# A change to a kernel

A Trainium2 kernel in raw Bass. Each change is traced through the code before it is run; then its result is given, and at the end why.

## The inputs

From the reference program:

~~~python
D_MODEL = 1024
BATCH = 1
SEQ = 256
DEPTH = 2
D_MIX = D_MODEL
HG_HEADS = 4
HG_DK = 64
HG_DV = 64
HG_QK = HG_HEADS * HG_DK
HG_W = HG_HEADS * HG_DV
GD_HEADS = 4
GD_DK = 128
GD_DV = 128
GD_QK = GD_HEADS * GD_DK
GD_W = GD_HEADS * GD_DV
RG_W = D_MIX - HG_W - GD_W
RG_BLOCKS = 4
RG_BD = RG_W // RG_BLOCKS
RG_C = 8.0
CONV_W = 4
D_FF = 2816
CHUNK = 64
EPS = 1e-6
SPLIT_SIZES = (HG_QK, HG_QK, HG_W, HG_W, GD_QK, GD_QK, GD_W, GD_W, GD_HEADS, GD_HEADS, RG_W, RG_W)
SPLIT_POINTS = tuple(int(p) for p in np.cumsum(SPLIT_SIZES)[:-1])
N_IN = int(sum(SPLIT_SIZES))
DEPTH_2 = 1
PLE_DIM = 256
RET_HEADS = 4
RET_QK_DIM = 256
RET_V_DIM = 512
RET_CHUNK = 128
RET_ROPE_BASE = 10000.0
DIL_GROUPS = ((128, 1), (512, 4), (2048, 16))
DIL_SLOTS = 8
DIL_HEAD_DIM = 64
DIL_BLOCK = 128
ROPE_THETA = 500000.0
ROPE_DIM = DIL_HEAD_DIM // 4
D_FF_2 = 4 * D_MODEL
RET_QK_W = RET_HEADS * RET_QK_DIM
RET_V_W = RET_HEADS * RET_V_DIM
DIL_HEADS = len(DIL_GROUPS) * DIL_SLOTS
def setup_inputs(seed=0):
    out = dict(first_inputs(seed))
    for name, value in second_inputs(seed + 1).items():
        if name != "x":
            out[name + "_2"] = value
    return out
def setup_inputs(seed=0):
    import zlib
    import numpy as np
    out = dict(_drawn_inputs(seed))
    spreads = {}
    factors = {'hg_norm_w': 4.696,
     'gd_norm_w': 3.373,
     'rg_br': 6.645,
     'rg_bi': 4.56,
     'norm_ffn2': 3.65,
     'b_gate_2': 8.0,
     'g_post_mix_2': 4.082,
     'g_pre_mlp_2': 12.963,
     'g_post_mlp_2': 19.656,
     'g_pre_ple_2': 33.549,
     'b_ple_gate_2': 64.0,
     'g_post_ple_2': 25.806}
    for name, (base, spread) in spreads.items():
        noise = np.random.default_rng([zlib.crc32(name.encode()), seed]).standard_normal(out[name].shape)
        drawn = base * np.exp(spread * noise) if base else spread * noise
        out[name] = jnp.asarray(drawn.astype(out[name].dtype))
    for name, factor in factors.items():
        out[name] = (out[name] * factor).astype(out[name].dtype)
    return out
~~~

## The kernel

This version passes the check below. Parts that the changes do not touch are left out, as marked.

~~~python
from contextlib import ExitStack
import numpy as np
import concourse.bass as bass
from concourse import mybir
ALU = mybir.AluOpType
ACT = mybir.ActivationFunctionType
AX = mybir.AxisListType
F32 = mybir.dt.float32
F32R = mybir.dt.float32r
I32 = mybir.dt.int32
P = 128
T = 256
NT = T // P
D = 1024
KD = D // P
DEPTH = 2
D_FF = 2816
PC = 256
PANEL = KD * PC
EPS = 1e-6
LEVELS = [64, 32, 16, 8, 4, 2, 1]
HG_H, HG_D = 4, 64
GD_H, GD_D = 4, 128
HP = P // 2
GATES0 = 4 * 256 + 4 * 512
RGX0 = GATES0 + 2 * GD_H
RET_H, RET_QK, RET_V = 4, 256, 512
# ... lines 28 to 34 stand in the diff
        ("g_post_ple_2", 8), ("b_gate_2", 16), ("b_ple_gate_2", 8), ("hg_lb", 4), ("hg_norm_w", 2),
        ("gd_norm_w", 2), ("gd_conv_w", 96), ("rg_conv_w", 16), ("rg_conv_b", 4), ("rg_br", 4),
# ... lines 37 to 89 left out
def build(nc, ap, out, stop_at=None):
    ctx = ExitStack()
    with ctx:
        def sb(name, shape, dt=F32):
            return ctx.enter_context(nc.sbuf_tensor(name, shape, dt))
        sems = {}
        def sem(name):
            if name not in sems:
                sems[name] = ctx.enter_context(nc.semaphore(name))
            return sems[name]
        raw = sb("raw", [P, RAW_SLOTS, PANEL])
        w_hi = sb("w_hi", [P, SPLIT_SLOTS, PANEL], F32R)
        w_lo = sb("w_lo", [P, SPLIT_SLOTS, PANEL], F32R)
# ... lines 103 to 107 left out
        u32 = sb("u32", [P, KD, T])
# ... lines 109 to 116 left out
        small = sb("small", [P, 160])
        bias = sb("bias", [P, 2])
        one_row = sb("one_row", [P, P])
        p32 = sb("p32", [P, 2, T])
        arena = sb("arena", [P, 17450])
        acc = ctx.enter_context(nc.psum_tensor("acc", [P, KD * T], F32))
        colb = ctx.enter_context(nc.psum_tensor("colb", [P, 3, 2 * T], F32))
        aux = ctx.enter_context(nc.psum_tensor("aux", [P, 2 * T], F32))
        bank = [acc[:, 512 * i:512 * i + 512] for i in range(4)]
        tail_c = {}
        def tail(l):
            return [colb[:, (tail_c[l] + i) % 3, :] for i in (2, 0, 1)] + [aux[:, :]]
        def c(name, i=0, n=1, rows=P):
            o = COL_AT[name] + i
            return cols[0:rows, o:o + n]
# ... lines 132 to 136 left out
        def view(at, *shape):
            n = int(np.prod(shape))
            v = arena[:, at:at + n]
            if len(shape) == 2:
                v = v.rearrange("p (a b) -> p a b", b=shape[1])
            if len(shape) == 3:
                v = v.rearrange("p (a b c) -> p a b c", b=shape[1], c=shape[2])
            return v
# ... lines 145 to 152 left out
        lt, sc = view(A0, 2, 4 * P), view(A0 + 1024, 2, 4 * P)
# ... lines 154 to 156 left out
        eq, xt, xx = view(A1, 4, P), view(A1 + 512, 2, 4 * P), view(A1 + 1536, 2, 2, 4 * HP)
        yl, rbeta = view(A1 + 2560, 2, 4 * HP), view(A1 + 2560, 4, T)
        dt_, vn = view(A1 + 3584, 2, 4 * P), view(A1 + 3584, 2, 4 * P)
        rr, vs = view(A1 + 1536, 4, P), view(A1 + 2048, 4, P)
        st, tmp = view(A1 + 2560, 4, P), view(A1 + 3072, 4, P)
        grs = lt.rearrange("p a (b t) -> p (a b) t", t=T)
        A2 = A1 + 4608
        hf, hq, hgate = view(A2, 2, T), view(A2 + 512, 2, T), view(A2 + 1024, 2, T)
# ... lines 165 to 171 stand in the diff
        rt, rrcp, rsq = view(A3 + 1536, 2, T), view(A3 + 2048, 2, T), view(A3 + 2560, 2, T)
# ... lines 173 to 175 left out
        hg_scores = [colb[:, 0, :], colb[:, 1, :], colb[:, 2, :], aux[:, :]]
# ... lines 177 to 183 stand in the diff
        halves = [slice(0, HP), slice(HP, P)]
# ... lines 185 to 219 left out
        schedule, panels, ops = [], [], []
# ... lines 221 to 227 left out
        def panel(src, kt, ncols, kind, xop, ready, **more):
            nonlocal n_col, n_act, n_dve, n_row
            r = dict(p=len(panels), src=src, kt=kt, nc=ncols, kind=kind, xop=xop, ready=ready, **more)
            if kind != "row" and early[0]:
                n_scaled[0] += 1
                r.update(xop=g_op(early[1]["ops"]), ready=[], gained=count["fill"] if early[0] == EARLY else None, scaled=n_scaled[0],
                         norm=count["norm"], fill=early[1], half=EARLY - early[0])
                early[0] -= 1
                fresh[0] = True
            elif kind != "row":
                r["fresh"], fresh[0] = fresh[0], False
            if kind != "row":
                r["c"] = n_col
                n_col += 1
                if r["by"] == "act":
                    n_act += 1
                    r["n"] = n_act
                else:
                    n_dve += 1
                    r["n"] = n_dve
                bank_users.append((r["by"], r["n"]))
            else:
                n_row += 1
            panels.append(r)
            schedule.append(("panel", r))
            return r
# ... lines 254 to 279 left out
        def step(name, **more):
            schedule.append((name, dict(panel=len(panels), nx=count["x"], op=len(ops), **more)))
        def g_op(n_ops):
            def get(kk):
                return tuple(gained_chunk(t, n_ops, kk // 2)[:, kk % 2, :] for t in (op_hi, op_lo))
# ... lines 285 to 313 left out
        def op_tiles(r):
            def get(kk):
                s = r["r"] % OP_SLOTS
                return op_hi[:, s, T * kk:T * kk + T], op_lo[:, s, T * kk:T * kk + T]
# ... lines 318 to 324 stand in the diff
                get = op_tiles(r)
            else:
                ready = base[0]
# ... lines 328 to 336 stand in the diff
            todo = None
            for i in range(n):
                g = panel(kpn(gate)[:, :, i * PC:(i + 1) * PC], KD, PC, "A", u_op, [("u_ready", 4 * f)],
                          by="act", evac=("silu_h", len(ops)))
# ... lines 341 to 354 left out
            row_gemm_panel(down, n - 1, todo, n == 1, True)
            x_update("half")
        def mixer(l):
# ... lines 358 to 365 stand in the diff
                step("op_lo", r=r)
                return r
# ... lines 368 to 382 left out
            cp(2560, PC, "A", ("silu", z[:, 0:2, :]))
# ... lines 384 to 404 stand in the diff
                for half in range(2):
# ... lines 406 to 408 left out
                    if half == 0:
# ... lines 410 to 429 stand in the diff
            if stop_at == "ffn1":
# ... lines 431 to 445 left out
            def cp(c0, kind, evac):
                return panel(w[:, :, c0:c0 + PC], KD, PC, kind, u_op, ready, by="act", evac=evac)["n"]
# ... lines 448 to 565 left out
        for i, (what, r) in enumerate(schedule):
# ... lines 567 to 569 left out
        def split_view(t, r):
            return t[:, r["p"] % SPLIT_SLOTS, 0:r["kt"] * r["nc"]]
# ... lines 572 to 578 left out
                eng.wait_ge(sem("panel_used"), r["panel"])
# ... lines 580 to 617 left out
                        sp.wait_ge(sem("w_lo_ready"), p - RAW_SLOTS + 1)
# ... lines 619 to 624 left out
        def _(pool):
            chain = [0]
            tt, ts = pool.tensor_tensor, pool.tensor_scalar
            def link(ins):
                chain[0] += 1
                ins.then_inc(sem("pool_chain"), 1)
                pool.wait_ge(sem("pool_chain"), chain[0])
# ... lines 632 to 640 left out
                pool.wait_ge(sem("rg_rcp"), l + 1)
# ... lines 642 to 660 left out
                pool.wait_ge(sem("act_evac"), r["evac"])
# ... lines 662 to 687 left out
            for what, r in schedule:
                if what in run:
                    run[what](r)
        @block.tensor
# ... lines 692 to 697 stand in the diff
                for name, v in r["ready"]:
                    if name not in late:
                        pe.wait_ge(sem(name), v)
                ready = dict(r["ready"])
                u_ready, op_ready = ready.get("u_ready"), ready.get("op_ready")
# ... lines 703 to 705 left out
                wh = split_view(w_hi, r).rearrange("p (k n) -> p k n", k=r["kt"])
                wl = split_view(w_lo, r).rearrange("p (k n) -> p k n", k=r["kt"])
                if r["kind"] == "row" and r["last"]:
                    pe.wait_ge(sem("w_lo_ready"), p + 1)
                    if op_ready:
                        pe.wait_ge(sem("op_ready"), op_ready)
                    for b in range(4):
                        for kk in range(r["kt"]):
                            xh, xl = r["xop"](kk)
                            for m in (2 * b, 2 * b + 1):
# ... lines 716 to 718 left out
                                last = mm(o, wl[:, kk, m_], xh, False, kk == r["kt"] - 1)
                        if b < 3:
                            last.then_inc(sem("acc_bank"), 1)
# ... lines 722 to 737 stand in the diff
                    for i, o in enumerate([colb[:, (r["c"] + i) % 3, :] for i in range(3)] + [aux[:, :]]):
# ... lines 739 to 742 left out
                        for m in range(2):
                            for kk in range(2):
                                xh, xl = r["xop"](kk)
# ... lines 746 to 750 left out
                elif r["kind"] == "W":
                    for ms in ((0, 1),) if r["half"] == 0 else ((0,), (1,)):
                        for part in range(3):
                            if part == 2:
                                pe.wait_ge(sem("w_lo_ready"), p + 1)
# ... lines 756 to 769 left out
                            pe.wait_ge(sem("w_lo_ready"), p + 1)
# ... lines 771 to 783 left out
                last.then_inc(sem("panel_used"), 1)
# ... lines 785 to 810 left out
                last.then_inc(sem("gd_ss"), 1)
# ... lines 812 to 821 left out
                last.then_inc(sem("rg_gates"), 1)
# ... lines 823 to 825 left out
                pe.wait_ge(sem("rg_gates_read"), l + 1)
# ... lines 827 to 831 left out
            def gd_scores(r):
# ... lines 833 to 840 left out
                last.then_inc(sem("gd_scores"), 1)
            def gd_x0(r):
                l = r["l"]
                for j in range(NT):
                    pe.wait_ge(sem("gd_x"), 2 * l + j + 1)
                    for h in range(GD_H):
                        for b in halves:
                            at = slice(HP * h, HP * h + HP)
                            last = mm(bank[j][b, at], xx[b, j, 1, at], ident[b, b])
                    last.then_inc(sem("gd_x0"), 1)
            def gd_y(r):
# ... lines 852 to 857 stand in the diff
                            for b in halves:
                                last = mm(bank[2 + j][b, at], ltc[b, j, at], xx[b, j, 0, at])
                        else:
                            last = mm(bank[2 + j][halves[1], at], lto[halves[0], j, at], xx[halves[0], j, 0, at])
                    last.then_inc(sem("gd_y"), 1)
            def gd_z(r):
# ... lines 864 to 880 left out
                    last.then_inc(sem("gd_z"), 1)
# ... lines 882 to 884 left out
                    pe.wait_ge(sem("act_evac"), r["evac"])
# ... lines 886 to 908 left out
            def hg_out(r):
# ... lines 910 to 920 left out
                for n in range(3):
                    if n:
                        pe.wait_ge(sem("gd_tok"), 3 * l + n)
                    else:
                        pe.wait_ge(sem("gd_solved"), 2 * l + 2)
                    for h in range(GD_H):
# ... lines 927 to 932 stand in the diff
                def new_values(j, b):
                    pe.wait_ge(sem("gd_r"), 2 * l + j + 1)
                    for h in range(GD_H):
                        last = mm(tail(l)[b][:, hs[h]], xt[:, j, hs[h]], rr[:, h, :])
                    last.then_inc(sem("gd_vn"), 1)
                new_values(0, 2)
                pe.wait_ge(sem("hg_sq"), l + 1)
                mm(tail(l)[1], head_ones, sq[:, 0:2, :].rearrange("p a b -> p (a b)")).then_inc(sem("hg_sum"), 1)
                pe.wait_ge(sem("gd_vs"), l + 1)
                for h in range(GD_H):
                    last = mm(tail(l)[0][:, hs[h]], ktok[:, h, :], vs[:, h, :])
                last.then_inc(sem("gd_state"), 1)
                pe.wait_ge(sem("gd_state_copied"), l + 1)
                for h in range(GD_H):
# ... lines 947 to 958 stand in the diff
# ... lines 959 to 963 left out
            def ret_scores(r):
                h = r["h"]
                if h == 0:
                    pe.wait_ge(sem("roped"), 2)
                    pe.wait_ge(sem("act_evac"), r["evac"])
# ... lines 969 to 1004 left out
                pe.wait_ge(sem("act_evac"), r["evac"])
# ... lines 1006 to 1067 left out
        def _(act):
            chain = [0]
            def link(ins):
                chain[0] += 1
                ins.then_inc(sem("act_chain"), 1)
                act.wait_ge(sem("act_chain"), chain[0])
# ... lines 1074 to 1077 left out
                    act.wait_ge(sem("panel_used"), p - SPLIT_SLOTS + 1)
# ... lines 1079 to 1081 left out
            def split_hi_to(p):
                while n_hi[0] <= min(p, n_panels - 1):
                    split_hi(panels[n_hi[0]])
                    n_hi[0] += 1
# ... lines 1086 to 1100 left out
                        act.wait_ge(sem("panel_used"), r["p"] + 1)
# ... lines 1102 to 1116 left out
                            act.wait_ge(sem("panel_used"), r["p"] + 1)
# ... lines 1118 to 1125 left out
                    act.wait_ge(sem("panel_used"), r["p"] + 1)
# ... lines 1127 to 1148 left out
                ins.then_inc(sem("act_evac"), 1)
            def ln_exp_tables():
                act.preload_act_table_set("natural_log_exp_and_others")
# ... lines 1152 to 1164 left out
                        act.wait_ge(sem("panel_used"), r["panel"])
# ... lines 1166 to 1215 left out
                    act.wait_ge(sem("panel_used"), ops[r["r"] - OP_SLOTS]["panel"] + 1)
# ... lines 1217 to 1233 left out
                act.wait_ge(sem("gd_conv"), 2 * (6 * l + i + 1))
# ... lines 1235 to 1239 left out
            def gd_ss(r):
                l = r["l"]
                ln_exp_tables()
                act.wait_ge(sem("gd_ss"), l + 1)
                flat = sq[:, :, :].rearrange("p a b -> p (a b)")
                act.activation(flat, acc[:, :], ACT.Ln, bias=bias_eps).then_inc(sem("gd_ss_read"), 1)
                act.wait_ge(sem("gd_ss_read"), l + 1)
                act.activation(flat[:, 0:1024], flat[:, 0:1024], ACT.Exp, scale=-0.5, bias=bias_lndk)
                act.activation(flat[:, 1024:2048], flat[:, 1024:2048], ACT.Exp, scale=-0.5).then_inc(sem("gd_rn"), 1)
            def rg_gates(r):
                l = r["l"]
                act.wait_ge(sem("rg_gates"), l + 1)
                for g in range(2):
                    for t in range(2):
                        ins = act.activation(r_ig[:, 2 * g + t, :], bank[g][:, T * t:T * t + T], ACT.Sigmoid,
                                             bias=c(("rg_br", "rg_bi")[g], 2 * l + t))
                ins.then_inc(sem("rg_gates_read"), 1)
                act.wait_ge(sem("rg_gates_read"), l + 1)
# ... lines 1258 to 1281 stand in the diff
                act.activation(de[:, n % 4, :], de[:, n % 4, :], ACT.Exp).then_inc(sem("hg_e"), 1)
            def gd_reset(l, j):
                yl4 = yl[:, j, :].rearrange("p (h t) -> p h t", t=HP)
                act.activation(yl4, bc(k("half_ident", 0, HP), 1, 4), ACT.Copy).then_inc(sem("gd_reset"), 1)
            def gd_x0(r):
                l = r["l"]
                for j in range(NT):
                    act.wait_ge(sem("gd_x0"), 2 * l + j + 1)
                    act.activation(xx[:, j, 0, :], bank[j][:, 0:4 * HP], ACT.Copy).then_inc(sem("gd_xx"), 1)
                for j in range(NT):
                    gd_reset(l, j)
            def gd_y(r):
                l, i = r["l"], r["i"]
                if i == 6:
                    b = halves[1]
                    for j in range(NT):
                        act.wait_ge(sem("gd_y"), 12 * l + 10 + j + 1)
# ... lines 1299 to 1302 left out
                    act.wait_ge(sem("gd_z"), 12 * l + 2 * (i - 1) + j + 1)
# ... lines 1304 to 1327 left out
                    act.activation(dst, aux[:, :], ACT.Copy).then_inc(sem("gd_tok"), 1)
# ... lines 1329 to 1344 left out
                        .then_inc(sem("gd_orstd"), 1)
# ... lines 1346 to 1356 left out
                    act.wait_ge(sem("op_ready"), r["op"] - 2)
# ... lines 1358 to 1373 left out
            def dil(r):
                def weights(a):
                    act.wait_ge(sem("dil_max"), a + 1)
                    d = ds_[a % 4]
                    for j in range(NT):
                        at, n = (0, 3 * P) if j == 0 else (3 * P, 6 * P)
                        ins = act.activation(d[:, at:at + n], d[:, at:at + n], ACT.Exp,
                                             bias=dneg[:, 2 * a + j:2 * a + j + 1],
# ... lines 1382 to 1389 left out
                for p in range(DIL_S // 2):
                    weights(2 * p)
                    weights(2 * p + 1)
                    turned(2 * p)
# ... lines 1394 to 1404 stand in the diff
        @block.vector
        def _(dve):
            chain = [0]
            def link(ins):
                chain[0] += 1
                ins.then_inc(sem("dve_chain"), 1)
                dve.wait_ge(sem("dve_chain"), chain[0])
            normed = [0]
            tt, ts, stt = dve.tensor_tensor, dve.tensor_scalar, dve.scalar_tensor_tensor
            def split_lo(r):
                p = r["p"]
                dve.wait_ge(sem("w_hi_ready"), p + 1)
                tt(split_view(w_lo, r), raw[:, p % RAW_SLOTS, 0:r["kt"] * r["nc"]],
                   split_view(w_hi, r).bitcast(F32), ALU.subtract).then_inc(sem("w_lo_ready"), 1)
            n_lo = [0]
            def split_lo_to(p):
                while n_lo[0] <= min(p, n_panels - 1) and not panels[n_lo[0]].get("gained"):
# ... lines 1422 to 1428 stand in the diff
                if r["kind"] in ("row", "W", "P"):
                    return
                src = colb[:, r["c"] % 3, :]
                if r.get("scaled"):
                    dve.wait_ge(sem("rstd_ready"), r["norm"])
                if r.get("scaled") or r["by"] == "dve":
                    dve.wait_ge(sem("panel_used"), r["p"] + 1)
                if r.get("scaled"):
                    s = src[:, 0:T * max(r["nc"] // P, 1)].rearrange("p (a t) -> p a t", t=T)
                    tt(s, s, bc(rstd[:, :], 1, r["nc"] // P), ALU.mult).then_inc(sem("scaled"), 1)
                    split_lo_to(r["p"] + 2)
                if r["by"] != "dve":
                    return
                if r.get("scaled"):
                    dve.wait_ge(sem("scaled"), r["scaled"])
                what = r["evac"]
                if what[0] == "h":
                    n = what[1]
                    dve.wait_ge(sem("act_evac"), what[2])
                    if n >= 2:
                        dve.wait_ge(sem("op_hi_ready"), n - 1)
                        dve.wait_ge(sem("op_ready"), n - 1)
                    tt(hid[:, n % 2, :], act_t[:, n % 2, :], src, ALU.mult).then_inc(sem("dve_evac"), 1)
                else:
                    dve.tensor_copy(what[1], src[0:what[3], 0:T]).then_inc(sem("dve_evac"), 1)
                    dve.wait_ge(sem("dve_evac"), r["n"])
            def relu2(r):
                dve.wait_ge(sem("act_evac"), r["evac"])
                n = r["r"]
                dve.wait_ge(sem("op_hi_ready"), n - 1)
                dve.wait_ge(sem("op_ready"), n - 1)
# ... lines 1460 to 1467 left out
                tt(op_lo[:, s, :], src, op_hi[:, s, :].bitcast(F32), ALU.subtract).then_inc(sem("op_ready"), 1)
# ... lines 1469 to 1490 left out
                dve.wait_ge(sem("panel_used"), r["panel"])
# ... lines 1492 to 1603 left out
            def rg_conv(r):
                l = r["l"]
                dve.wait_ge(sem("act_evac"), r["evac"])
                conv("rg_xc", xc, rg_in, lambda tap, t: c("rg_conv_w", 8 * l + 2 * tap + t), range(4), lambda t: c("rg_conv_b", 2 * l + t))
            def gd_conv(r):
                l, i = r["l"], r["i"]
                dve.wait_ge(sem("act_evac"), r["evac"])
                conv("gd_conv", qkv[:, 2 * i:2 * i + 2, :], gd_in[:, 2 * i:2 * i + 2, :],
                     lambda tap, t: c("gd_conv_w", 48 * l + 12 * tap + 2 * i + t), range(3))
            def gd_ss(r):
                l = r["l"]
# ... lines 1615 to 1625 stand in the diff
                for t in range(2):
# ... lines 1627 to 1633 stand in the diff
                dve.wait_ge(sem("gd_qk"), l + 1)
                link(tt(eq, qkv[:, 0:4, P:T], eq, ALU.mult))
                dve.tensor_copy(dlast, dt_[:, 0, :].rearrange("p (h t) -> p h t", t=P)[:, :, P - 1])
                dve.wait_ge(sem("gd_scores"), l + 1)
                for j in range(NT):
                    link(tt(lt[:, j, :], bank[j], dt_[:, j, :], ALU.mult))
                    rb = rbeta[:, :, P * j:P * j + P]
# ... lines 1641 to 1654 stand in the diff
                    if i < 6:
                        dve.wait_ge(sem("gd_y"), 12 * l + 2 * (i - 1) + j + 1)
                        dve.wait_ge(sem("gd_reset"), 10 * l + 2 * (i - 1) + j + 1)
# ... lines 1658 to 1678 stand in the diff
                l, i = r["l"], r["n"]
# ... lines 1680 to 1686 left out
                tt(dv[:, :, 0, :], mid, cv[:, :, 0, :], ALU.subtract).then_inc(sem("hg_de"), 1)
            def hg_products(l, i):
                n = ([P] + LEVELS)[i]
                dve.wait_ge(sem("hg_e"), 8 * l + i + 1)
                dv = de[:, i % 4, :].rearrange("p (b two n) -> p b two n", two=2, n=n)
                tt(dv[:, :, 1, :], dv[:, :, 1, :], by_block(hq, n)[:, :, 1, :], ALU.mult)
                tt(dv[:, :, 0, :], dv[:, :, 0, :], by_block(hk, n)[:, :, 0, :], ALU.mult).then_inc(sem("hg_qk"), 1)
            def hg_collect(l, n):
# ... lines 1695 to 1706 left out
                if n == 8:
                    link(ins)
                    v = [t[halves[1]].rearrange("p a b t -> p (a b) t") for t in (hat, hatc)]
                    ins = dve.tensor_copy(v[0][:, :, HP:P], v[1])
                ins.then_inc(sem("hg_copied"), 1)
# ... lines 1712 to 1719 stand in the diff
                    hg_collect(l, n - 1)
            def hg_out(r):
                l = r["l"]
                hg_collect(l, 8)
# ... lines 1724 to 1761 stand in the diff
                    dve.wait_ge(sem("dec_loaded"), 16)
# ... lines 1763 to 1771 left out
            def ya_(r):
                dve.wait_ge(sem("panel_used"), r["panel"])
                dve.tensor_copy(ya.rearrange("p a b -> p (a b)"), acc[:, :]).then_inc(sem("ya_ready"), 1)
# ... lines 1775 to 1778 left out
                dve.wait_ge(sem("act_evac"), r["evac"])
# ... lines 1780 to 1832 left out
                dve.wait_ge(sem("act_evac"), r["evac"])
# ... lines 1834 to 1836 left out
                dve.wait_ge(sem("panel_used"), r["panel"])
# ... lines 1838 to 1840 left out
            def mixed(r):
                i = r["i"]
                s = slice(2 * i, 2 * i + 2)
                dve.wait_ge(sem("act_evac"), r["evac"])
# ... lines 1845 to 1847 left out
                if i < 2:
                    dve.wait_ge(sem("op_hi_ready"), r["dil_op"])
                    dve.wait_ge(sem("op_ready"), r["dil_op"])
                tt(u32[:, s, :], yb[:, s, :], ya[:, s, :], ALU.add).then_inc(sem("mixed_ready"), 1)
            def ple(r):
                dve.wait_ge(sem("act_evac"), r["evac"])
                for b in range(4):
                    g = gate_t[:, 2 * b:2 * b + 2, :].rearrange("p a b -> p (a b)")
                    tt(g, g, ple_e[:, 2 * b:2 * b + 2, :].rearrange("p a b -> p (a b)"), ALU.mult)\
# ... lines 1857 to 1863 stand in the diff
                   "ple": ple, "relu2": relu2, "setup": setup, "setup_rest": setup_rest, "gate_rcp": gate_rcp,
# ... lines 1865 to 1867 left out
            dve.memset(one_row[:, :], 1.0).then_inc(sem("ones_set"), 1)
# ... lines 1869 to 1913 left out
~~~

## The check

Each version is built for the chip and then run in the instruction-level simulator with its race detector on. The run must end, and the outputs must be finite and agree with the reference within bounds. A version can fail by a data race, a semaphore race, a deadlock, NaN or inf, wrong values, a read of memory that it has not written, or a refusal by the build. The simulator fills memory that was never written with NaN and refuses most reads of bytes that still belong to an earlier tile.

## Change 1, to the kernel above

~~~diff
--- before.py
+++ after.py
@@ -28,7 +28,7 @@
 DIL_G, DIL_S, DIL_D = 3, 8, 64
 DIL_HALF = DIL_D // 4 // 2
 RAW_SLOTS, SPLIT_SLOTS, OP_SLOTS = 3, 2, 4
-AHEAD = ("gd_ss", "spread", "rg_scan", "hg_prep")
+AHEAD = ("gd_ss", "spread")
 EARLY = 2
 COLS = [("norm_ffn1", 16), ("norm_mix", 16), ("norm_ffn2", 16), ("norm_final", 8), ("g_pre_mix_2", 8),
         ("g_post_mix_2", 8), ("g_pre_mlp_2", 8), ("g_post_mlp_2", 8), ("g_pre_ple_2", 8),
@@ -165,7 +165,7 @@
         hv, rgate = view(A2 + 1536, NT, T), view(A2 + 2048, 2, T)
         rg_in = view(A2 + 2560, 2, T + 3)
         A3 = A2 + 2560 + 2 * (T + 3)
-        hk, hcum, ho = view(A3, 2, T), view(A3 + 512, 2, T), view(A3 + 512, 2, T)
+        hk, hcum, ho = u32[:, 2:4, :], u32[:, 4:6, :], view(A3 + 512, 2, T)
         hat, hatc = view(A3 + 1024, 2, 4, P), view(A3 + 2560, 2, 4, HP)
         hax = view(A3 + 2048, 2, 2 * P)
         xc, r_ig = view(A3, 2, T), view(A3 + 512, 4, T)
@@ -177,7 +177,7 @@
         hrs = act_t[:, 0, :]
         gcol = small[:, 0:16]
         gexp = small[:, 16:20]
-        dlast = small[:, 136:140]
+        dlast, bgexp = small[:, 136:140], small[:, 140:144]
         sp4 = small[:, 20:24]
         lbv, omlb = small[:, 24:28], small[:, 28:32]
         neg_a = small[0:8, 32:34]
@@ -318,7 +318,7 @@
             return get
         def kpn(w):
             return w.rearrange("(k p) n -> p k n", p=P)
-        def row_gemm_panel(w, i, r, first, last, base=None):
+        def row_gemm_panel(w, i, r, first, last, base=None, woven=False):
             if r is not None:
                 ready = [("op_ready", r["r"] + 1)]
                 r["panel"] = len(panels)
@@ -328,9 +328,10 @@
                 get = (lambda kk, i=i: base[1](2 * i + kk))
             if first and acc_reader[0]:
                 ready = ready + [acc_reader[0]]
-            panel(kpn(w)[:, 2 * i:2 * i + 2, :], 2, D, "row", get, ready, first=first, last=last)
+            p = panel(kpn(w)[:, 2 * i:2 * i + 2, :], 2, D, "row", get, ready, first=first, last=last, woven=woven)
             if last:
                 count["group"] += 1
+            return p
         def ffn(layer, gain, gate, up, down):
             f = pre_norm(gain, KD * layer)
             n = D_FF // PC
@@ -358,8 +359,8 @@
             f = pre_norm("norm_mix", KD * l)
             w = kpn(ap["w_in"][l])
             ready = [("u_ready", 4 * f)]
-            def cp(c0, n, kind, evac, by="act"):
-                return panel(w[:, :, c0:c0 + n], KD, n, kind, u_op, ready, by=by, evac=evac)["n"]
+            def cp(c0, n, kind, evac, by="act", **more):
+                return panel(w[:, :, c0:c0 + n], KD, n, kind, u_op, ready, by=by, evac=evac, **more)["n"]
             def y_operand(i, ready):
                 r = operand(u32[:, 2 * i:2 * i + 2, :].rearrange("p a b -> p (a b)"), [ready])
                 step("op_hi", r=r)
@@ -384,21 +385,22 @@
             step("gd_conv", l=l, i=5, evac=e)
             step("gd_ss", l=l)
             step("gate_cum", l=l)
-            cp(256, PC, "A", ("sigmoid", hf))
+            f = cp(256, PC, "A", ("sigmoid", hf))
             step("rg_gates", l=l)
             e = cp(0, PC, "A", ("silu", hq))
+            step("hg_log", l=l, evac=f)
+            step("rg_scan", l=l)
             step("spread", l=l)
-            step("rg_scan", l=l)
+            step("hg_cum", l=l, evac=e)
+            for n in range(3):
+                step("hg_exponents", l=l, n=n)
             d = cp(RGX0 + PC, PC, "A", ("gelu", rgate))
             step("gd_scores", l=l)
             cp(768, PC, "A", ("silu", hgate))
+            step("gd_x0", l=l)
+            step("hg_first", l=l)
+            e = cp(512, PC, "B", ("copy", hv, 0), next_later=True)
             step("rg_end", l=l, evac=d)
-            step("gd_x0", l=l)
-            step("hg_prep", l=l, evac=e)
-            for n in range(3):
-                step("hg_exponents", l=l, n=n)
-            e = cp(512, PC, "B", ("copy", hv, 0))
-            y_rg = y_operand(3, ("rg_y", l + 1))
             n = 0
             for i in range(1, 7):
                 step("gd_y", l=l, i=i)
@@ -410,20 +412,26 @@
                         step("gd_z", l=l, i=i)
                     if n <= 9 and (half == 0 or i <= 3) and n + 2 < 8:
                         step("hg_exponents", l=l, n=n + 2)
-            step("hg_out", l=l)
+                if i == 2:
+                    y_rg = y_operand(3, ("rg_y", l + 1))
+                if i in (3, 5):
+                    step("split_ahead", n=len(panels) + (i == 5))
             acc_reader[0] = ("gd_solved", 2 * l + 2)
-            row_gemm_panel(ap["w_out"][l], 3, y_rg, True, False)
+            woven = row_gemm_panel(ap["w_out"][l], 3, y_rg, True, False, woven=True)
+            step("hg_out", l=l, woven=woven)
             step("gd_chunks", l=l)
             y_hg = y_operand(0, ("hg_y", l + 1))
             step("gd_norm", l=l)
             row_gemm_panel(ap["w_out"][l], 0, y_hg, False, False)
             tail_c[l] = n_col
             ready = [("gd_orstd", 2 * l + 1)]
+            step("gd_out", l=l, i=0)
+            y_gd = y_operand(1, ("gd_out", 2 * l + 1))
             e = cp(2560 + PC, PC, "A", ("silu", z[:, 2:4, :]))
-            step("gd_out", l=l, evac=e)
-            for i in range(2):
-                y_gd = y_operand(1 + i, ("gd_out", 2 * l + i + 1))
-                row_gemm_panel(ap["w_out"][l], 1 + i, y_gd, False, i == 1)
+            step("gd_out", l=l, i=1, evac=e)
+            row_gemm_panel(ap["w_out"][l], 1, y_gd, False, False)
+            y_gd = y_operand(2, ("gd_out", 2 * l + 2))
+            row_gemm_panel(ap["w_out"][l], 2, y_gd, False, True)
             x_update("whole")
         for l in range(DEPTH):
             ffn(l, "norm_ffn1", ap["ffn1_gate"][l], ap["ffn1_up"][l], ap["ffn1_down"][l])
@@ -692,6 +700,20 @@
         def _(pe):
             def mm(o, a, b, start=True, stop=True):
                 return pe.matmul(o, a, b, start=start, stop=stop, skip_group_check=True)
+            def row_part(r, part):
+                wh = split_view(w_hi, r).rearrange("p (k n) -> p k n", k=r["kt"])
+                wl = split_view(w_lo, r).rearrange("p (k n) -> p k n", k=r["kt"])
+                op_ready = dict(r["ready"]).get("op_ready")
+                if part == 1:
+                    pe.wait_ge(sem("w_lo_ready"), r["p"] + 1)
+                if part == 2 and op_ready:
+                    pe.wait_ge(sem("op_ready"), op_ready)
+                for kk in range(r["kt"]):
+                    xh, xl = r["xop"](kk)
+                    for m in range(KD):
+                        last = mm(acc[:, T * m:T * m + T], (wh, wl, wh)[part][:, kk, P * m:P * m + P], (xh, xh, xl)[part],
+                                  r["first"] and part == 0 and kk == 0 and m % 2 == 0, False)
+                return last
             def gemm(r):
                 p = r["p"]
                 late = ("u_ready", "op_ready")
@@ -722,16 +744,10 @@
                 elif r["kind"] == "row":
                     if op_ready:
                         pe.wait_ge(sem("op_hi_ready"), op_ready)
-                    for part in range(3):
-                        if part == 1:
-                            pe.wait_ge(sem("w_lo_ready"), p + 1)
-                        if part == 2 and op_ready:
-                            pe.wait_ge(sem("op_ready"), op_ready)
-                        for kk in range(r["kt"]):
-                            xh, xl = r["xop"](kk)
-                            for m in range(KD):
-                                last = mm(acc[:, T * m:T * m + T], (wh, wl, wh)[part][:, kk, P * m:P * m + P], (xh, xh, xl)[part],
-                                          r["first"] and part == 0 and kk == 0 and m % 2 == 0, False)
+                    for part in range(1 if r["woven"] else 3):
+                        last = row_part(r, part)
+                    if r["woven"]:
+                        return
                 elif r["kind"] == "P":
                     pe.wait_ge(sem("w_lo_ready"), p + 1)
                     pe.wait_ge(sem("op_ready"), op_ready)
@@ -852,6 +868,8 @@
                 l, i = r["l"], r["i"]
                 for j in range(NT):
                     pe.wait_ge(sem("gd_xx"), 12 * l + 2 * (i - 1) + j + 1)
+                    if i == 1:
+                        pe.wait_ge(sem("gd_sc"), 2 * l + j + 1)
                     for h in range(GD_H):
                         at = slice(HP * h, HP * h + HP)
                         if i < 6:
@@ -927,6 +945,10 @@
                         src = qkv[:, 8 + h, P * n:P * n + P] if n < 2 else qkv[:, 4 + h, 0:P]
                         last = pe.transpose(aux[:, P * h:P * h + P], src, ident)
                     last.then_inc(sem("gd_turned"), 1)
+                    if n < 2:
+                        last = row_part(r["woven"], n + 1)
+                    if n == 1:
+                        last.then_inc(sem("panel_used"), 1)
             def gd_chunks(r):
                 l = r["l"]
                 hs = [slice(P * h, P * h + P) for h in range(GD_H)]
@@ -947,12 +969,14 @@
                     last = mm(tail(l)[1][:, hs[h]], qkv[:, 4 + h, P:T], st[:, h, :])
                 last.then_inc(sem("gd_ks"), 1)
                 new_values(1, 3)
+                o = [tail(l)[(2, 0)[h // 2]][:, T * (h % 2):T * (h % 2) + T] for h in range(GD_H)]
+                pe.wait_ge(sem("gd_vn0_copied"), l + 1)
+                for h in range(GD_H):
+                    mm(o[h][:, 0:P], vn[:, 0, hs[h]], sc[:, 0, hs[h]], h % 2 == 0, True)
+                    mm(o[h][:, P:T], st[:, h, :], eq[:, h, :], False, False)
                 pe.wait_ge(sem("gd_vn_copied"), l + 1)
                 for h in range(GD_H):
-                    o = tail(l)[(2, 0)[h // 2]][:, T * (h % 2):T * (h % 2) + T]
-                    mm(o[:, 0:P], vn[:, 0, hs[h]], sc[:, 0, hs[h]])
-                    mm(o[:, P:T], vn[:, 1, hs[h]], sc[:, 1, hs[h]], True, False)
-                    last = mm(o[:, P:T], st[:, h, :], eq[:, h, :], False, True)
+                    last = mm(o[h][:, P:T], vn[:, 1, hs[h]], sc[:, 1, hs[h]], False, True)
                     if h % 2:
                         last.then_inc(sem("gd_o"), 1)
             def gd_norm(r):
@@ -1258,24 +1282,25 @@
                 for t in range(2):
                     ins = act.activation(rt[:, t, :], r_ig[:, t, :], ACT.Tanh, scale=sp4[:, 2 * l + t:2 * l + t + 1])
                 ins.then_inc(sem("rg_tanh"), 1)
+            def hg_log(r):
+                ln_exp_tables()
+                act.wait_ge(sem("hg_f"), r["l"] + 1)
+                act.activation(hcum, hcum, ACT.Ln).then_inc(sem("hg_logf"), 1)
             def rg_scan(r):
                 l = r["l"]
+                link(act.activation(rrcp, rt, ACT.Ln, bias=one_row[:, 0:1]))
+                act.activation(rrcp, rrcp, ACT.Exp, scale=-1.0).then_inc(sem("rg_rcp"), 1)
                 act.wait_ge(sem("rg_tc"), l + 1)
                 link(act.activation(rsq, rsq, ACT.Ln))
                 act.activation(rsq, rsq, ACT.Exp, scale=0.5).then_inc(sem("rg_root"), 1)
             def spread(r):
                 l = r["l"]
-                ln_exp_tables()
                 act.wait_ge(sem("gates_diff"), l + 1)
                 act.activation(dt_, dt_, ACT.Exp)
                 act.activation(eq, acc[:, 1024:2048].rearrange("p (h t) -> p h t", t=T)[:, :, P:T], ACT.Exp)
                 act.activation(gexp, gcol[:, 12:16], ACT.Exp).then_inc(sem("gates_read"), 1)
-            def hg_prep(r):
-                l = r["l"]
-                act.preload_act_table_set("natural_log")
-                act.wait_ge(sem("hg_f"), l + 1)
-                act.activation(hcum, hcum, ACT.Ln).then_inc(sem("hg_logf"), 1)
-                ln_exp_tables()
+            def split_ahead(r):
+                split_hi_to(r["n"])
             def hg_exponents(r):
                 l, n = r["l"], r["n"]
                 act.wait_ge(sem("hg_de"), 8 * l + n + 1)
@@ -1394,11 +1419,11 @@
                     turned(2 * p + 1)
             run = {"panel": panel, "norm_sum": norm_sum, "op_hi": op_hi_, "setup": setup, "gate_rows": gate_rows,
                    "gd_conv": gd_conv, "gd_ss": gd_ss, "rg_gates": rg_gates, "rg_scan": rg_scan, "spread": spread,
-                   "hg_prep": hg_prep, "hg_exponents": hg_exponents, "gd_x0": gd_x0, "gd_y": gd_y, "gd_z": gd_z, "hg_out": hg_out,
+                   "hg_log": hg_log, "split_ahead": split_ahead, "hg_exponents": hg_exponents, "gd_x0": gd_x0, "gd_y": gd_y, "gd_z": gd_z, "hg_out": hg_out,
                    "gd_chunks": gd_chunks, "gd_norm": gd_norm, "ret_sines": ret_sines, "ret_values": ret_values,
                    "ret_norm": ret_norm, "dil_sines": dil_sines, "dil_turn": dil_turn, "dil": dil}
             for what, r in schedule:
-                if what in AHEAD + ("gate_rows", "gd_conv", "rg_gates", "gd_chunks"):
+                if what in AHEAD + ("gate_rows", "gd_conv", "rg_gates", "gd_chunks", "hg_log"):
                     split_hi_to(r["panel"] + 1)
                 if what in run:
                     run[what](r)
@@ -1422,7 +1447,7 @@
                     split_lo(panels[n_lo[0]])
                     n_lo[0] += 1
             def panel(r):
-                split_lo_to(r["p"] + 1)
+                split_lo_to(r["p"] + (0 if r.get("next_later") else 1))
                 if r.get("scaled") and r["half"] == 0:
                     split_lo_to(r["p"] + 2)
                     fill(r["fill"])
@@ -1615,11 +1640,8 @@
                 dve.wait_ge(sem("gd_rn"), l + 1)
                 tt(qkv[:, 0:8, :], qkv[:, 0:8, :], sq[:, :, :], ALU.mult).then_inc(sem("gd_qk"), 1)
             def rg_scan(r):
-                l = r["l"]
-                dve.wait_ge(sem("rg_tanh"), l + 1)
+                dve.wait_ge(sem("rg_tanh"), r["l"] + 1)
                 ts(rsq, rt, 1e-19, None, ALU.max).then_inc(sem("rg_tc"), 1)
-                link(ts(rrcp, rt, 1.0, None, ALU.add))
-                dve.reciprocal(rrcp, rrcp).then_inc(sem("rg_rcp"), 1)
             def rg_end(r):
                 l = r["l"]
                 dve.wait_ge(sem("rg_ab"), l + 1)
@@ -1627,7 +1649,11 @@
                     ins = dve.tensor_tensor_scan(r_ig[:, t, :], rt[:, t, :], r_ig[:, 2 + t, :], 0.0, ALU.mult, ALU.add)
                 link(ins)
                 dve.wait_ge(sem("act_evac"), r["evac"])
-                tt(u32[:, 6:8, :], r_ig[:, 0:2, :], rgate, ALU.mult).then_inc(sem("rg_y"), 1)
+                link(tt(u32[:, 6:8, :], r_ig[:, 0:2, :], rgate, ALU.mult))
+                dve.memset(hat[halves[1], :, :, 0:HP], 0.0)
+                dve.memset(hatc, 0.0).then_inc(sem("rg_y"), 1)
+            def split_ahead(r):
+                split_lo_to(r["n"])
             def gd_scores(r):
                 l = r["l"]
                 dve.wait_ge(sem("gates_read"), l + 1)
@@ -1641,14 +1667,15 @@
                     l4 = lt[:, j, :].rearrange("p (h t) -> p h t", t=P)
                     c4, o4, x4, n4 = (v.rearrange("p (h t) -> p h t", t=HP)
                                       for v in (ltc[:, j, :], lto[:, j, :], xx[:, j, 1, :], xx[:, j, 0, :]))
-                    tt(sc[:, j, :], bank[2 + j], dt_[:, j, :], ALU.mult)
                     lo, hi = halves
                     for dst, src in ((c4[lo], (lo, slice(0, 4), lo)), (c4[hi], (hi, slice(0, 4), hi)), (o4[lo], (lo, slice(0, 4), hi))):
                         ins = stt(dst, l4[src], -1.0, rb[src], ALU.mult, ALU.mult)
                     link(ins)
                     link(tt(n4, c4, bc(k("masks", 5 * HP, HP), 1, 4), ALU.mult))
                     tt(x4, bc(k("half_ident", 0, HP), 1, 4), n4, ALU.add).then_inc(sem("gd_x"), 1)
-                    dve.memset(xt[hi, j, :].rearrange("p (h t) -> p h t", t=P)[:, :, 0:HP], 0.0)
+                for j in range(NT):
+                    tt(sc[:, j, :], bank[2 + j], dt_[:, j, :], ALU.mult).then_inc(sem("gd_sc"), 1)
+                    dve.memset(xt[halves[1], j, :].rearrange("p (h t) -> p h t", t=P)[:, :, 0:HP], 0.0)
             def gd_y(r):
                 l, i = r["l"], r["i"]
                 for j in range(NT):
@@ -1658,21 +1685,24 @@
                         dve.copy_predicated(yl[:, j, :].rearrange("p (h t) -> p h t", t=HP),
                                             bc(k("masks_t", (5 - i) * HP, HP).bitcast(I32), 1, 4),
                                             bank[2 + j][:, 0:4 * HP].rearrange("p (h t) -> p h t", t=HP)).then_inc(sem("gd_y_copied"), 1)
-            def hg_prep(r):
+            def hg_log(r):
                 l = r["l"]
                 dve.wait_ge(sem("act_evac"), r["evac"])
                 for t in range(2):
                     ins = ts(hf[:, t, :], hf[:, t, :], omlb[:, 2 * l + t:2 * l + t + 1], lbv[:, 2 * l + t:2 * l + t + 1], ALU.mult, ALU.add)
                 link(ins)
                 ts(hcum, hf, 1e-19, None, ALU.max).then_inc(sem("hg_f"), 1)
-                ts(hk, hf, -1.0, 1.0, ALU.mult, ALU.add)
-                dve.memset(hat[halves[1], :, :, 0:HP], 0.0)
-                dve.memset(hatc, 0.0)
-                link(ts(hq, hq, HG_D ** -0.5, None, ALU.mult))
+                link(ts(hk, hf, -1.0, 1.0, ALU.mult, ALU.add))
+            def hg_cum(r):
+                l = r["l"]
+                dve.wait_ge(sem("act_evac"), r["evac"])
+                ts(hq, hq, HG_D ** -0.5, None, ALU.mult)
                 dve.wait_ge(sem("hg_logf"), l + 1)
                 for t in range(2):
                     ins = dve.tensor_tensor_scan(hf[:, t, :], one_row[:, 0:1].broadcast_to([P, T]), hcum[:, t, :], 0.0, ALU.mult, ALU.add)
                 link(ins)
+            def hg_first(r):
+                hg_products(r["l"], 0)
             def by_block(v, n):
                 return v.rearrange("p a b -> p (a b)").rearrange("p (b two n) -> p b two n", two=2, n=n)
             def hg_exponents(r):
@@ -1712,8 +1742,6 @@
                 dve.wait_ge(sem("hg_copied"), 9 * l + n + 1)
             def hg_level(r):
                 l, n = r["l"], r["n"]
-                if n == 0:
-                    hg_products(l, 0)
                 if n + 1 < 8:
                     hg_products(l, n + 1)
                 if n:
@@ -1724,38 +1752,40 @@
                 dve.wait_ge(sem("gd_solved"), 2 * l + 2)
             def gd_chunks(r):
                 l = r["l"]
-                dve.wait_ge(sem("gd_tok"), 3 * l + 3)
                 v4 = [vtok[:, j, :].rearrange("p (h t) -> p h t", t=P) for j in range(2)]
                 def col(v):
                     return bc(v, 2, P)
                 def beta(j):
                     return col(gcol[:, 8 * j:8 * j + 4])
+                dve.wait_ge(sem("gd_tok"), 3 * l + 1)
                 tt(rr, v4[0], beta(0), ALU.mult).then_inc(sem("gd_r"), 1)
+                dve.wait_ge(sem("gd_tok"), 3 * l + 2)
+                tt(tmp, v4[1], beta(1), ALU.mult)
+                stt(bgexp, gcol[:, 8:12], -1.0, gexp, ALU.mult, ALU.mult)
                 dve.wait_ge(sem("gd_vn"), 2 * l + 1)
                 tt(vs, tail(l)[2].rearrange("p (h t) -> p h t", t=P), col(dlast), ALU.mult).then_inc(sem("gd_vs"), 1)
-                dve.tensor_copy(vn[:, 0, :], tail(l)[2])
+                dve.tensor_copy(vn[:, 0, :], tail(l)[2]).then_inc(sem("gd_vn0_copied"), 1)
                 dve.wait_ge(sem("hg_rstd"), l + 1)
                 for t in range(2):
                     ins = stt(u32[:, t, :], ho[:, t, :], c("hg_norm_w", l), hrs[:, T * t:T * t + T], ALU.mult, ALU.mult)
                 link(ins)
                 tt(u32[:, 0:2, :], u32[:, 0:2, :], hgate, ALU.mult).then_inc(sem("hg_y"), 1)
                 dve.wait_ge(sem("gd_ks"), l + 1)
-                link(tt(tmp, tail(l)[1].rearrange("p (h t) -> p h t", t=P), col(gexp), ALU.mult))
-                link(tt(tmp, v4[1], tmp, ALU.subtract))
-                tt(rr, tmp, beta(1), ALU.mult).then_inc(sem("gd_r"), 1)
+                for h in range(GD_H):
+                    ins = stt(rr[:, h, :], tail(l)[1][:, P * h:P * h + P], bgexp[:, h:h + 1], tmp[:, h, :], ALU.mult, ALU.add)
+                ins.then_inc(sem("gd_r"), 1)
                 dve.wait_ge(sem("gd_vn"), 2 * l + 2)
                 dve.tensor_copy(vn[:, 1, :], tail(l)[3]).then_inc(sem("gd_vn_copied"), 1)
             def gd_out(r):
-                l = r["l"]
-                for i in range(2):
-                    s = slice(2 * i, 2 * i + 2)
-                    if i:
-                        dve.wait_ge(sem("act_evac"), r["evac"])
-                    y = u32[:, 2 + 2 * i:4 + 2 * i, :]
-                    dve.wait_ge(sem("gd_orstd"), 2 * l + i + 1)
-                    link(stt(y, tail(l)[(2, 0)[i]].rearrange("p (a t) -> p a t", t=T), c("gd_norm_w", l), grs[:, s, :],
-                             ALU.mult, ALU.mult))
-                    tt(y, y, z[:, s, :], ALU.mult).then_inc(sem("gd_out"), 1)
+                l, i = r["l"], r["i"]
+                s = slice(2 * i, 2 * i + 2)
+                if i:
+                    dve.wait_ge(sem("act_evac"), r["evac"])
+                y = u32[:, 2 + 2 * i:4 + 2 * i, :]
+                dve.wait_ge(sem("gd_orstd"), 2 * l + i + 1)
+                link(stt(y, tail(l)[(2, 0)[i]].rearrange("p (a t) -> p a t", t=T), c("gd_norm_w", l), grs[:, s, :],
+                         ALU.mult, ALU.mult))
+                tt(y, y, z[:, s, :], ALU.mult).then_inc(sem("gd_out"), 1)
             def ret_scores(r):
                 h = r["h"]
                 if h == 0:
@@ -1857,7 +1887,7 @@
                         .then_inc(sem("gated_ready"), 1)
             run = {"panel": panel, "op_lo": op_lo_, "gained": gained, "x_update": x_update, "gate_rows": gate_rows,
                    "rg_conv": rg_conv, "gd_conv": gd_conv, "gd_ss": gd_ss, "rg_scan": rg_scan, "rg_end": rg_end,
-                   "spread": spread, "gd_scores": gd_scores, "gd_y": gd_y, "hg_prep": hg_prep, "hg_exponents": hg_exponents,
+                   "spread": spread, "gd_scores": gd_scores, "gd_y": gd_y, "hg_log": hg_log, "hg_cum": hg_cum, "hg_first": hg_first, "split_ahead": split_ahead, "hg_exponents": hg_exponents,
                    "hg_level": hg_level, "hg_out": hg_out, "gd_chunks": gd_chunks, "gd_out": gd_out,
                    "ret_scores": ret_scores, "ret_norm": ret_norm, "ya": ya_,
                    "dil_rope": dil_rope, "dil": dil, "gate_ya": gate_ya, "mixed": mixed, "yb": yb_, "dil_end": dil_end,
~~~

### Trace

1. Hunks in order.
- `AHEAD` loses `rg_scan` and `hg_prep`.
- `hk`, `hcum` move to `u32[:, 2:4]`, `u32[:, 4:6]`; `bgexp` is `small[:, 140:144]`.
- `row_gemm_panel` gets `woven` and returns its panel; `cp` takes extra keys.
- The mixer schedule is reordered: `hg_log`, `rg_scan`, `spread`, `hg_cum`, the first exponents, then `gd_scores`, `gd_x0`, `hg_first`, `rg_end`; `y_rg` moves into the loop; `split_ahead` is new; `gd_out` is split in two.
- PE: `row_part`, the woven return, the `gd_sc` wait, parts 1 and 2 inside `hg_out`, and `gd_chunks` outputs begun after `gd_vn0_copied`.
- ACT: `hg_log`; `rg_scan` now makes `rrcp`; `spread` drops its table preload.
- DVE: `rg_scan` drops the reciprocal; `rg_end` takes the `hat` memsets; `gd_scores` moves `sc`; `gd_chunks` uses `bgexp`; `hg_cum` and `hg_first` are new.

2. `hk`/`hcum` in `u32`. Could `gd_out` or the norm still need those bytes? `gd_out` i=0 writes `u32[:, 2:4]` on DVE after `gd_orstd`, and the last printed `hk` reader is `hg_products(l, 7)`, earlier on DVE. `hcum` is written by DVE, rewritten by ACT after `hg_f`, and scanned by DVE after `hg_logf`. The older normalised contents precede `u_ready`, which the projection panels waited on, and `hg_log` waits for the evacuation of one of them. This closes.

3. `hat` and `hatc`. With `A3` as base, `hat` covers 1024..2048, over `r_ig[:, 2:4]` and `rt`; `hatc` covers 2560..3072, over `rsq`. The memsets follow `link(tt(u32[:, 6:8, :], ...))`, after the linked scans, and `rg_ab` was awaited. `hg_first` touches only `de`, `hq`, `hk`. The first `hg_collect` comes later on DVE. This closes.

4. Weaving. Let the woven panel be W. At i=3 `split_ahead` asks for W; at i=5, with `len(panels)` still W, it asks for W+1. With two split slots, W+1 needs `panel_used` through W-1, the `hv` panel, already issued. DVE `panel(W)` then has nothing to add. PE runs part 0 and returns without `panel_used`. In `hg_out`, n=0 runs part 1 after `w_lo_ready` W+1; n=1 runs part 2 and increments `panel_used` once. ACT's `gd_chunks` request for W+2 needs that increment and comes after its `hg_out`. ACT's left-out `panel` body is not guessed at. On the printed lines no cycle appears.

5. PSUM in the woven group. Part 0 at kk=0 uses start for even m, so each of four acc banks has its bits cleared once; the odd m overwrites, and the rest add. The turns between parts go to `aux`, another bank. The `gd_solved` wait still guards acc. This closes.

6. `gd_scores` and `sc`. `sc[:, j]` reads `bank[2 + j]` after `gd_x` has fired, so could PE overwrite it in `gd_y`? For l=0, PE at i=1 waits for `gd_sc` 1, then 2, and DVE increments it after each multiply. `yl` lies over `rbeta`: ACT resets it after `gd_x0` reaches 2, hence after both `rb` reads. This closes.

7. `gd_chunks`. `rr = ks * (-beta*gexp) + beta*v1` equals the old `beta*(v1 - gexp*ks)`. `bgexp` and `tmp` precede a later `link(ins)` on DVE, so both have landed. PE starts the output in `tail(l)[2]` after `gd_vn0_copied`, which follows the `vs` read on DVE. `tail(l)[0]` was released by `gd_state_copied`. For h=0 start clears the bank; columns P:T and h=1 find clear bits and overwrite; the `vn[:, 1]` products then add. Any other user of small columns 140:144 lies in left-out lines. The printed arithmetic closes.

8. `gd_out` and operands. i=0 waits for `gd_orstd` 2l+1, and the operand follows before the z panel. The z panel uses ring slot `tail_c`, which is `tail(l)[1]`, while the outputs sit in [2] and [0]. i=1 still waits for its evacuation. This closes.

9. `rt` on ACT. It is written by `ins = act.activation(rt[:, t, :], r_ig[:, t, :], ACT.Tanh, ...)` with `ins.then_inc(sem("rg_tanh"), 1)`, and no wait follows in `rg_gates`. The new reader is `link(act.activation(rrcp, rt, ACT.Ln, bias=one_row[:, 0:1]))`, the first line of ACT `rg_scan`, ahead of `act.wait_ge(sem("rg_tc"), l + 1)`. Does another wait cover the tanh?

10. The steps between are the `hq` panel, `hg_log`, then `rg_scan`. `hg_log` waits for `hg_f`. DVE raises it after `act_evac` reaches `r["evac"]`, which is `f`, the `hf` panel evacuated before `rg_gates`; so `hg_f` says nothing about the tanh. DVE's `rg_tanh` wait is in its own `rg_scan`, after `hg_log`, and reaches ACT only through `rg_tc`, too late. The `hq` panel waits for `panel_used`, and its hi split was requested before the tanh. Nothing printed orders the read after the write. The Trainium skill's VectorE page measures stale same-engine reads, including a ScalarE accumulator output used as the next op's scale, and calls for a semaphore. The same ACT code pays such a wait at `gd_ss_read` and `rg_gates_read`. The `hq` evacuation is partly left out and could contain a self-wait.

11. The same move affects a second pair. DVE used to issue `rsq` from `rt`, then the reciprocal that raised `rg_rcp`, so `rg_rcp` also covered DVE's read of `rt`. Now ACT raises `rg_rcp` before it waits for `rg_tc`. Pool does `pool.wait_ge(sem("rg_rcp"), l + 1)`. By `rg_end`, `rt` holds the scan's multiplier and not the tanh, so `rt` is rewritten in between, and no printed DVE or ACT line does it. If Pool writes it after `rg_rcp` but before `rg_root`, with no other wait that covers DVE's read, it is unordered with DVE's `ts(rsq, rt, 1e-19, None, ALU.max)`. Those Pool lines are left out, so this stays possible.

12. Weighing. The weaving, PSUM bits, aliases and algebra hold. What fails to close is `rt`: ACT reads it without the wait that used to come through `rg_tc`, and `rg_rcp` no longer covers DVE's read. The ACT read is met first. Both are unordered accesses to SBUF, and values would usually still be right, so the race detector would be what reports them. The forecast is a data race on `rt`, with the left-out evacuation and Pool lines as the main doubt.

Verdict before the run: it fails with a data race (chance of passing: 40 in 100).

### Result

The version failed with a data race.

~~~text
RaceCondition: Single-core race (core 0)
READ(arena) without proper synchronization with prior op WRITE(arena) which is Activation instruction #149, but this READ is only synchronized with Activation instructions through #148.
Prior Instruction I-17276 : ACT Activation wait:S[rg_gates_read]>=1 out=[dt.float32@arena_set+15402:[[17450, 128], [1, 256]]] in=[dt.float32@arena_set+14378:[[17450, 128], [1, 256]], 0, dt.float32@small_set+20:[[160, 128], [1, 1]], 0] func=ActivationFunctionType.Tanh 
Current Instruction I-17286 : ACT Activation out=[dt.float32@arena_set+15914:[[17450, 128], [1, 512]]] in=[dt.float32@arena_set+15402:[[17450, 128], [1, 512]], dt.float32@one_row_set:[[128, 128], [1, 1]], 1, 0] func=ActivationFunctionType.Ln  update:S[act_chain]++1
~~~

## Trying a fix

Steps 9 and 10 found it: Activation #149, the `Tanh` writing 256 elements at 15402, is the second half of `rt`; the current `Ln` reads all 512, synchronized only through #148. Taking the `rg_tc` wait first also mends the pair in step 11.

~~~diff
--- before.py
+++ after.py
@@ -1289,7 +1289,7 @@
             def rg_scan(r):
                 l = r["l"]
+                act.wait_ge(sem("rg_tc"), l + 1)
                 link(act.activation(rrcp, rt, ACT.Ln, bias=one_row[:, 0:1]))
                 act.activation(rrcp, rrcp, ACT.Exp, scale=-1.0).then_inc(sem("rg_rcp"), 1)
-                act.wait_ge(sem("rg_tc"), l + 1)
                 link(act.activation(rsq, rsq, ACT.Ln))
                 act.activation(rsq, rsq, ACT.Exp, scale=0.5).then_inc(sem("rg_root"), 1)
~~~

DVE raises `rg_tc` after waiting for `rg_tanh` and reading `rt`, so ACT's read follows both tanh writes, and `rg_rcp` again carries DVE's read to Pool. DVE's `rg_scan` needs nothing from ACT's `rg_scan`, so the earlier wait closes no cycle, and no count changes. The remaining risk is a second fault hidden behind this one, in the woven panel, the aliases in `u32` or left-out lines. Chance of passing: 70 in 100.

The patched version failed with a data race.

~~~text
RaceCondition: Single-core race (core 0)
READ(arena) without proper synchronization with prior op WRITE(arena) which is Activation instruction #211, but this READ is only synchronized with Activation instructions through #210.
Prior Instruction I-17388 : ACT Activation wait:S[gd_turned]>=3 out=[dt.float32@arena_set+5120:[[17450, 128], [1, 512]]] in=[dt.float32@aux_set:[[512, 128], [1, 512]], 0, 1, 0] func=ActivationFunctionType.Copy  update:S[gd_tok]++1
Current Instruction I-4275 :  PE Matmult wait:S[gd_vs]>=1 out=[dt.float32@colb_set+1024:[[1536, 128], [1, 128]]] in=[dt.float32@arena_set+8228:[[17450, 128], [1, 128]], dt.float32@arena_set+5120:[[17450, 128], [1, 128]]] start_tensor_calc=True stop_tensor_calc=True tile_size=(128, 128) tile_position=(0, 0) 
~~~

### A second try, on top of the first

The first fault is gone; another that it hid now shows. The prior instruction is the ACT copy at `gd_turned` 3, #211, writing 512 elements at 5120. The current one is the PE state matmul after `gd_vs`, which reads `ktok` at 5120 and `vs` at 8228, synchronized through #210. DVE's old first wait for `gd_tok` 3l+3 carried all three copies to PE through `gd_r` and `gd_vs`. The change split it into 3l+1 and 3l+2, enough for `v4[0]` and `v4[1]`, but nothing now carries the third copy. PE must wait for 3l+3 before the state product. This also orders `new_values(1, 3)`, which overwrites `aux`, after that copy's read of `aux`. Restoring DVE's wait at its start would undo the split; PE is the reader.

~~~diff
--- before.py
+++ after.py
@@ -961,4 +961,5 @@
                 pe.wait_ge(sem("hg_sq"), l + 1)
                 mm(tail(l)[1], head_ones, sq[:, 0:2, :].rearrange("p a b -> p (a b)")).then_inc(sem("hg_sum"), 1)
+                pe.wait_ge(sem("gd_tok"), 3 * l + 3)
                 pe.wait_ge(sem("gd_vs"), l + 1)
                 for h in range(GD_H):
~~~

ACT raises `gd_tok` to 3l+3 on the copy itself, so PE then has both the written `ktok` and a released `aux`. PE issues the third turn in `hg_out`, before `gd_chunks`, so the wait closes no cycle, and three increments a layer match the count. Another dependence that the old DVE wait carried, or a clash in the left-out lines of `gd_norm` and the operands, may still show. Chance of passing: 74 in 100.

The patched version passed the check.

The pass confirms that the two moved or added waits order the reported reads of `rt` and `ktok`; the patched version was not run on a chip. The patch cures both, but the first adds more order than its read needs: `rg_tanh` would do, and the overlap with DVE's `max` goes. Columns from 15402 are the first half of `rt`, not "the second half". Mending step 11's pair rested on left-out Pool lines. "PE must wait" is too strong: DVE could wait before raising `gd_vs`.

## Why change 1 failed

The deciding rule comes from the messages: program order on one engine, TensorE's matmuls apart, does not synchronize a read with an earlier write, and a semaphore wait covers only the instructions that it counts and what is ordered ahead of them, directly or through another engine. Before the change, DVE computed `rrcp` behind its own `rg_tanh` wait, and ACT's `rg_scan` began with the `rg_tc` wait.

The second fault has the same rule across engines: a wait that covers part of a series of copies says nothing of the last one.

Harm on a chip is unclear for the first fault. The Trainium skill's VectorE page measures stale same-engine reads but says one intervening DVE op removes them; here the intervening ops, `hg_log`'s `Ln` among them, are on ACT.

The trace in hindsight. Steps 9 and 10 decided it and named the first reported pair. Step 10 cited the stale-read measurement without the page's remark on an intervening op, so the measurement does not show that the chip would read stale values here. The first message settles its doubt about the left-out `hq` evacuation: it did not order the tanh.

Step 7 checked the algebra but did not follow the dropped DVE wait `dve.wait_ge(sem("gd_tok"), 3 * l + 3)` to PE's read of `ktok`, which the second message reports.

Step 12 went too far: it called both accesses to `rt` unordered, where step 11 had left the second only possible. No message reports that second pair, and the patched version puts the `rg_tc` wait ahead of `rg_rcp`, so its pass does not show whether the pair was a fault.

To carry over. When a computation moves to another engine, or a wait is split or dropped, check that each read is still ordered after its write, directly or through another engine, including reads on other engines that the old wait covered, because the wait that stood on the old engine does not move with the work.
